# A change to a kernel

A Trainium2 kernel in raw Bass for eight cores. Each change is traced through the code before it is run; then its result is given, and at the end why.

## The inputs

From the reference program:

~~~python
D_MODEL = 1024
BATCH = 1
SEQ = 256
DEPTH = 1
PLE_DIM = 256
MOBA_HEADS = 8
MOBA_HEAD_DIM = 64
MOBA_BLOCK = 256
MOBA_TOPK = 3
MOBA_Q_CHUNK = 32
ROPE_THETA = 500000.0
PARTIAL_ROT = MOBA_HEAD_DIM // 4
MOBA_W = MOBA_HEADS * MOBA_HEAD_DIM
MLA_HEADS = 8
MLA_Q_LORA = 512
MLA_KV_LORA = 256
MLA_NOPE = 64
MLA_ROPE = 32
MLA_V = 64
MLA_QK = MLA_NOPE + MLA_ROPE
MLA_ROPE_THETA = 10000.0
ATTN_Q_BLOCK = 128
PEER_HEADS = 8
PEER_N_KEYS = 128
PEER_N_EXPERTS = PEER_N_KEYS * PEER_N_KEYS
PEER_KEY_DIM = 256
PEER_TOPK = 16
PEER_TOKEN_CHUNK = 128
N_BRANCH = 2
IN_SPLITS = [MOBA_W, 2 * MOBA_W, 3 * MOBA_W, 3 * MOBA_W + MLA_Q_LORA,
             3 * MOBA_W + MLA_Q_LORA + MLA_KV_LORA,
             3 * MOBA_W + MLA_Q_LORA + MLA_KV_LORA + MLA_ROPE,
             3 * MOBA_W + MLA_Q_LORA + MLA_KV_LORA + MLA_ROPE + D_MODEL]
IN_COLS = 3 * MOBA_W + MLA_Q_LORA + MLA_KV_LORA + MLA_ROPE + N_BRANCH * D_MODEL
DEEPNORM_ALPHA = (2.0 * DEPTH) ** 0.25
NEG_INF = -1e30
def setup_inputs(seed: int = 0) -> dict:
    key = jax.random.key(seed)
    ks = jax.random.split(key, 24)
    f32 = jnp.float32
    L, D = DEPTH, D_MODEL
    def nrm(k, shape, scale):
        return jax.random.normal(k, shape, f32) * scale
    return {
        "x": nrm(ks[0], (BATCH, SEQ, D), 1.0),
        "p": nrm(ks[1], (DEPTH, BATCH, SEQ, PLE_DIM), 1.0),
        "w_in": nrm(ks[2], (L, D, IN_COLS), D ** -0.5),
        "b_gates": nrm(ks[3], (L, N_BRANCH, D), 0.02),
        "mla_q_norm": 1.0 + nrm(ks[4], (L, MLA_Q_LORA), 0.02),
        "w_q_up": nrm(ks[5], (L, MLA_Q_LORA, MLA_HEADS * MLA_QK), MLA_Q_LORA ** -0.5),
        "mla_kv_norm": 1.0 + nrm(ks[6], (L, MLA_KV_LORA), 0.02),
        "w_kv_up": nrm(ks[7], (L, MLA_KV_LORA, MLA_HEADS * (MLA_NOPE + MLA_V)), MLA_KV_LORA ** -0.5),
        "w_branch_moba": nrm(ks[8], (L, MOBA_W, D), MOBA_W ** -0.5),
        "w_branch_mla": nrm(ks[9], (L, MLA_HEADS * MLA_V, D), (MLA_HEADS * MLA_V) ** -0.5),
        "w_out": nrm(ks[10], (L, D, D), D ** -0.5 * DEEPNORM_BETA),
        "ln1_g": 1.0 + nrm(ks[11], (L, D), 0.02),
        "ln1_b": nrm(ks[12], (L, D), 0.02),
        "peer_w_q": nrm(ks[13], (L, D, PEER_HEADS * PEER_KEY_DIM), D ** -0.5),
        "peer_sub_keys": nrm(ks[14], (L, PEER_HEADS, 2, PEER_N_KEYS, PEER_KEY_DIM // 2), (PEER_KEY_DIM // 2) ** -0.5),
        "peer_u": nrm(ks[15], (L, PEER_N_EXPERTS, D), D ** -0.5),
        "peer_v": nrm(ks[16], (L, PEER_N_EXPERTS, D), DEEPNORM_BETA),
        "w_ple_proj": nrm(ks[17], (L, PLE_DIM, D), PLE_DIM ** -0.5 * DEEPNORM_BETA),
        "w_ple_gate": nrm(ks[18], (L, D, D), D ** -0.5),
        "b_ple_gate": nrm(ks[19], (L, D), 0.02),
        "ln2_g": 1.0 + nrm(ks[20], (L, D), 0.02),
        "ln2_b": nrm(ks[21], (L, D), 0.02),
    }
def setup_inputs(seed=0):
    import zlib
    import numpy as np
    out = dict(_drawn_inputs(seed))
    spreads = {}
    factors = {'b_gates': 8.0,
     'mla_q_norm': 7.383,
     'mla_kv_norm': 5.68,
     'b_ple_gate': 30.446,
     'ln2_g': 8.792,
     'ln2_b': 8.126}
    for name, (base, spread) in spreads.items():
        noise = np.random.default_rng([zlib.crc32(name.encode()), seed]).standard_normal(out[name].shape)
        drawn = base * np.exp(spread * noise) if base else spread * noise
        out[name] = __import__('jax').numpy.asarray(drawn.astype(out[name].dtype))
    for name, factor in factors.items():
        out[name] = (out[name] * factor).astype(out[name].dtype)
    return out
~~~

## The kernel

This version passes the check below. Parts that the changes do not touch are left out, as marked.

~~~python
from contextlib import ExitStack
import numpy as np
import concourse.bass as bass
from concourse import mybir
CORES = 8
P = 128
D = 1024
T = 256
NT = T // P
KD = D // P
TC = T // CORES
Q = P // TC
DQ = D // Q
KQ = DQ // P
H = 8
DH = 64
ROT = DH // 4
QLORA, KVLORA, ROPE = 512, 256, 32
DQK = DH + ROPE
W = H * DH
Q0, K0, V0, CQ0, CKV0 = 0, W, 2 * W, 3 * W, 3 * W + QLORA
GATE0 = CKV0 + KVLORA + ROPE
CKR = KVLORA + ROPE
KL, KK, KW = QLORA // P, KVLORA // P, W // P
PH, NK, DKH, TK = 8, 128, 128, 16
HP = 2 * PH
HQ = HP // Q
PLE = 256
KP = PLE // P
EXPERTS = NK * NK
WARM, WARM_FROM = 3, 24
GATHERS = PH * TK // Q
SLOTS = 8
EXPERTS_FROM = (0, TK // 2, TK)
PLE_EARLY = 3
WE = 4
HALVES = 2
HC = DQ // HALVES
PROJ_BANKS = (2, 6)
ROUTE_BANKS = ((4, 5, 6), (0, 1, 3))
ALPHA = 2.0 ** 0.25
LN_EPS, RMS_EPS = 1e-5, 1e-6
NEG = -1e30
LOWEST = -3.0e38
F32 = mybir.dt.float32
U32 = mybir.dt.uint32
ALU = mybir.AluOpType
ACT = mybir.ActivationFunctionType
AX_X = mybir.AxisListType.X
C_ID, C_TOK, C_IOTA, C_POS, C_ROPE = 0, P, P + TC, P + TC + TK, P + TC + TK + 1
ROPE_W = 2 * ROT + 2 * ROPE
OWN = NT
C_QN = C_ROPE + (NT + 1) * ROPE_W
C_KVN = C_QN + KL
C_P = C_KVN + KK
C_COLS = C_P + KP * TC
R_GATE, R_LN1, R_PLE, R_LN2 = 0, 2, 4, 5
ROWS = 7
R_POS, R_SEL = ROWS * DQ, ROWS * DQ + T
ROW_CHUNKS = R_SEL // 512
KB = 1024
class Steps:
    def __init__(self, sem):
        self.sem = sem
        self.n = 0
    def done(self, ins):
        ins.then_inc(self.sem, 1)
        self.n += 1
    def wait(self, eng):
        eng.wait_ge(self.sem, self.n)
def memory(nc):
    m = {}
    base = -(-nc.sbuf_base // 32) * 32
    def put(name, shape, off, dt=F32):
        m[name] = nc.alloc_sbuf_tensor_at(name, shape, dt, offset=base + off)
        return off + -(-int(np.prod(shape[1:])) * 4 // 32) * 32
# ... lines 77 to 94 left out
    put("w_ple_gate", [P, KD, D], d)
    for s in range(SLOTS):
        half = SLOTS // 2
        put(f"uv{s}", [P, 2 * D], (b if s < half else a) + s % half * 2 * D * 4)
    o = put("consts", [P, C_COLS], d + 32 * KB)
# ... lines 100 to 168 left out
WIDE = ("w_k", "w_q", "w_v", "w_cq", "w_gate0", "w_gate1", "w_br", "w_out", "pwq0", "pwq1")
BLOCKS = ("w_ple_gate", "w_ple_proj")
GAP = 1024
PIECES = {"head": 2, "rows4": 1, "consts": 1, "w_k": 2, "w_q": 1, "w_v": 2, "w_cq": 1, "w_kv_up": 1, "w_q_up": 1,
          "w_gate0": 1, "w_gate1": 1, "w_br": 2, "w_out": 4, "subk": 1, "pwq0": 4, "pwq1": 4, "w_ple_gate": KD,
          "w_ple_proj": HALVES * KP}
SIGNALS = (
# ... lines 176 to 184 left out
def rope(nc, dve, dv, src, dst, tmp, table, heads, rot, done):
    half = rot // 2
    cos = table[:, 0:rot].unsqueeze(1).to_broadcast([P, heads, rot])
    sin = table[:, rot:2 * rot].unsqueeze(1).to_broadcast([P, heads, rot])
    a, b = (tmp[:, i, 0:heads * rot].rearrange("p (h d) -> p h d", d=rot) for i in range(2))
    dv.done(nc.vector.tensor_tensor(a, src, cos, ALU.mult))
    dv.done(nc.vector.tensor_tensor(b[:, :, 0:half], src[:, :, half:rot], sin[:, :, 0:half], ALU.mult))
    dv.done(nc.vector.tensor_tensor(b[:, :, half:rot], src[:, :, 0:half], sin[:, :, half:rot], ALU.mult))
    dv.wait(dve)
    done.done(nc.vector.tensor_tensor(dst, a, b, ALU.add))
    done.wait(dve)
def program(nc, io):
# ... lines 197 to 209 left out
    with ExitStack() as ctx:
        ps = [ctx.enter_context(nc.psum_tensor(f"bank{b}", [P, 512], F32)) for b in range(8)]
        s = {n: ctx.enter_context(nc.semaphore(n)) for n in SIGNALS}
        loaded = {n: [ctx.enter_context(nc.semaphore(f"{n}_piece{i}_in")) for i in range(count)] for n, count in PIECES.items()}
        uv_in = [ctx.enter_context(nc.semaphore(f"uv_slot{i}_in")) for i in range(SLOTS)]
        block = ctx.enter_context(nc.Block())
        def tile(bank, c, a, b):
            return ps[bank][c * TC:(c + 1) * TC, a:b]
        def cut(x, c):
            return x[:, c * TC:(c + 1) * TC]
        def arrived(eng, name, k=0):
            steps = m[name].shape[1] // PIECES[name]
            if k % steps == 0:
                eng.wait_ge(loaded[name][k // steps], 16)
        @block.sync
        def _(sp):
            def load(name, pieces=None):
                steps = m[name].shape[1] // PIECES[name]
                for i in range(PIECES[name]) if pieces is None else pieces:
                    k = slice(i * steps, (i + 1) * steps)
                    sp.dma_start(m[name][:, k], io[name][:, k]).then_inc(loaded[name][i], 16)
# ... lines 231 to 251 left out
        def _(pool):
            def gather(dst, table, index, arrived):
                pool.indirect_dma_start(out=dst, out_offset=None, in_=table, in_offset=bass.IndirectOffsetOnAxis(ap=index, axis=0)
                                        ).then_inc(arrived, 16)
            for g in range(GATHERS):
                if g in EXPERTS_FROM:
                    pool.wait_ge(s["experts_ready"], EXPERTS_FROM.index(g) + 1)
                if g >= SLOTS:
                    pool.wait_ge(s["values_done"], g - SLOTS + 1)
                else:
                    pool.wait_ge(s["pq_full"], g // (SLOTS // 2) + 1)
                gather(m[f"uv{g % SLOTS}"][:], io["uv"], m["expert"][:, g:g + 1], uv_in[g % SLOTS])
            for k in range(PLE_EARLY, KD):
                pool.dma_start(m["w_ple_gate"][:, k], io["w_ple_gate"][:, k]).then_inc(loaded["w_ple_gate"][k], 16)
# ... lines 266 to 268 left out
        def _(pe):
            def all_tokens(name, bank, full):
                cols = m[name].shape[2]
                for k in range(KD):
                    arrived(pe, name, k)
                    for n in range(NT):
                        last = nc.tensor.matmul(ps[bank + n][:, 0:cols], m["xT"][:, k, n * P:(n + 1) * P],
                                                m[name][:, k, :], start=(k == 0), stop=(k == KD - 1))
                last.then_inc(full, 1)
            def quartered(bank, at, cols, stationary, name, first=True, begin=0, steps=None, between=None):
                steps = m[name].shape[1] if steps is None else steps
                for k in range(steps):
                    arrived(pe, name, begin + k)
                    for c in range(Q):
                        last = nc.tensor.matmul(tile(bank, c, at, at + cols), stationary(k),
                                                m[name][:, begin + k, c * cols:(c + 1) * cols],
                                                start=(first and k == 0), stop=(k == steps - 1))
                    if between and k < steps - 1:
                        between(k)
                return last
            def turn(bank, at, x, width=P):
                return nc.tensor.transpose(ps[bank][0:width, at:at + P], x, ident)
# ... lines 291 to 410 left out
            def repeat(c):
                nc.tensor.matmul(ps[(2, 7)[c // 2]][:, c % 2 * DQ:(c % 2 + 1) * DQ], m["select"][:, c].rearrange("p j t -> p (j t)"),
                                 m["h"][:], start=True, stop=True).then_inc(s["hrep_full"], 1)
# ... lines 414 to 435 left out
            def keep_warm(cols):
                nc.tensor.matmul(ps[3][:, 256:256 + cols], ident, m["h_rep"][:, 0:cols], start=True, stop=True)
            for g in range(GATHERS):
                pe.wait_ge(s["diag_ready"], g + 1)
                for c in range(Q):
                    last = nc.tensor.matmul(tile(7, c, 0, DQ), m["w_diag"][:, g % WE, :],
                                            m[f"uv{g % SLOTS}"][:, D + c * DQ:D + (c + 1) * DQ],
                                            start=(g == 0), stop=(g == GATHERS - 1))
                last.then_inc(s["values_done"], 1)
# ... lines 445 to 473 left out
            def copy(dst, src):
                return nc.scalar.activation(dst, src, ACT.Copy)
            def spread(i, z, centred, var_part, var_full, std_ready):
                nc.scalar.activation(warm[:, 0:1], ident[:, 0:1], ACT.Sqrt)
                act.wait_ge(centred, 1)
                nc.scalar.activation(m["squared"][:], z, ACT.Square, accum_out=squares[:, i:i + 1]).then_inc(var_part, 1)
                act.wait_ge(var_full, 1)
                nc.scalar.activation(root[:, i:i + 1], ps[0][:, 2:3], ACT.Sqrt, bias=ln_eps).then_inc(std_ready, 1)
# ... lines 482 to 543 left out
            copy(m["mergedT"][:].rearrange("p i t -> p (i t)"), ps[6][:, 0:DQ]).then_inc(s["mergedT_ready"], 1)
            spread(0, m["z"][:], s["centred"], s["var_part"], s["var_full"], s["std_ready"])
            act.wait_ge(s["hT_full"], 1)
            copy(m["hT"][:].rearrange("p i t -> p (i t)"), ps[1][:, 0:DQ]).then_inc(s["hT_ready"], 1)
            for e, (pq, turned, _) in enumerate(ROUTE_BANKS):
                two = slice(2 * e, 2 * e + 2)
                act.wait_ge(s["pq_full"], e + 1)
                copy(m["pq"][:, two, :].rearrange("p i d -> p (i d)"), ps[pq][:, 0:2 * DKH]).then_inc(s["pq_ready"], 1)
                act.wait_ge(s["pqT_full"], e + 1)
                copy(m["pqT"][:, two, :].rearrange("p i d -> p (i d)"), ps[turned][:, 0:2 * P]).then_inc(s["pqT_ready"], 1)
                act.wait_ge(s["hrep_full"], 2 * e + 2)
                copy(m["h_rep"][:, e * 512:(e + 1) * 512], ps[(2, 7)[e]][:, :]).then_inc(s["hrep_ready"], 1)
            act.wait_ge(s["gate_in"], 1)
            for e in range(2):
                last = nc.scalar.activation(m["ex"][:, e, :], m["best"][:, e, :], ACT.Exp, bias=nbest[:, e:e + 1],
                                            accum_out=total[:, e:e + 1])
            last.then_inc(s["gate_exp"], 1)
            for g in range(GATHERS):
                act.wait_ge(s["dot_ready"], g + 1)
                nc.scalar.activation(m["act_gelu"][:, g:g + 1], m["act"][:, g:g + 1], ACT.Gelu).then_inc(s["gelu_ready"], 1)
            nc.scalar.activation(warm[:, 1:2], ident[:, 0:1], ACT.Sigmoid)
            act.wait_ge(s["rT_full"], 1)
            copy(m["rT"][:, 0, :], ps[1][:, 0:P]).then_inc(s["rT_even"], 1)
            act.wait_ge(s["logits_full"], 1)
            nc.scalar.activation(m["ple"][:], ps[4][:, 0:DQ], ACT.Sigmoid).then_inc(s["ple_sig"], 1)
            nc.scalar.activation(warm[:, 0:1], ident[:, 0:1], ACT.Sqrt)
            for i in range(HALVES):
                half = slice(i * HC, (i + 1) * HC)
                act.wait_ge(s["mean2_part"], i + 1)
                nc.scalar.activation(m["squared"][:, half], m["z2"][:, half], ACT.Square,
                                     accum_out=squares2[:, i:i + 1]).then_inc(s["var2_part"], 1)
            act.wait_ge(s["bias2_ready"], 1)
            act.wait_ge(s["var2_full"], 1)
            nc.scalar.activation(root[:, 1:2], ps[3][:, 0:1], ACT.Sqrt, bias=var_bias).then_inc(s["std2_ready"], 1)
        @block.vector
        def _(dve):
            dv = Steps(s["dve_step"])
            ckv_ready, k_roped, q_roped, qm_roped = (Steps(x) for x in (s["ckv_ready"], s["k_roped"], s["q_roped"], s["qm_roped"]))
            def table(which, rot):
                o = C_ROPE + which * ROPE_W + (0 if rot == ROT else 2 * ROT)
                return m["consts"][:, o:o + 2 * rot]
            def scale_and_shift(i, z, gain, std_ready, out, done):
                dv.done(nc.vector.tensor_tensor(out, z, rows[:, gain, :], ALU.mult))
                dve.wait_ge(std_ready, 1)
                dv.done(nc.vector.reciprocal(root[:, i:i + 1], root[:, i:i + 1]))
                dv.wait(dve)
                nc.vector.scalar_tensor_tensor(out=out, in0=out, scalar=root[:, i:i + 1], in1=rows[:, gain + 1, :],
                                               op0=ALU.mult, op1=ALU.add).then_inc(done, 1)
            nc.vector.memset(rms_eps, RMS_EPS)
            nc.vector.memset(ln_eps, LN_EPS)
            for name in ("qz", "qnz", "qrT"):
                nc.vector.memset(m[name][:], 0.0)
            nc.vector.memset(m["krT"][:], 0.0).then_inc(s["zeroed"], 1)
            arrived(dve, "consts")
            nc.vector.tensor_copy(m["select"][:], ident.rearrange("p (c t) -> p c t", c=Q).unsqueeze(2).to_broadcast([P, Q, Q, TC]))
            nc.vector.tensor_scalar(m["avg"][:].rearrange("p (j t) -> p j t", j=Q), tok.unsqueeze(1).to_broadcast([P, Q, TC]),
                                    1.0 / D, None, ALU.mult)
            dve.wait_ge(s["rows_ready"], ROW_CHUNKS)
            nc.vector.tensor_scalar(m["mask"][:], ps[3 + ROW_CHUNKS][:, R_POS % 512:R_POS % 512 + T],
                                    m["consts"][:, C_POS:C_POS + 1], NEG, ALU.is_gt, ALU.mult).then_inc(s["consts_made"], 1)
            dve.wait_ge(s["ckv_root"], 1)
            dv.done(nc.vector.reciprocal(rs, rs))
            dv.wait(dve)
            for n in range(NT):
                dv.done(nc.vector.tensor_scalar(m["ckv"][:, n, 0:KVLORA], ps[n][:, 0:KVLORA], rs[:, n:n + 1], None, ALU.mult))
                rope(nc, dve, dv, ps[n][:, KVLORA:CKR].unsqueeze(1), m["ckv"][:, n, KVLORA:CKR].unsqueeze(1), m["rope_tmp"],
                     table(n, ROPE), 1, ROPE, ckv_ready)
            for n in range(NT):
                dve.wait_ge(s["k_copied"], n + 1)
                x = m["k"][:, n, :].rearrange("p (h d) -> p h d", d=DH)[:, :, 0:ROT]
                rope(nc, dve, dv, x, x, m["rope_tmp"], table(n, ROT), H, ROT, k_roped)
            dve.wait_ge(s["ckvT_full"], 1)
            nc.vector.tensor_tensor(m["ckvT"][:], ps[0][:, :].rearrange("p (k t) -> p k t", t=T),
                                    m["consts"][:, C_KVN:C_KVN + KK].unsqueeze(2).to_broadcast([P, KK, T]),
                                    ALU.mult).then_inc(s["ckvT_ready"], 1)
            dve.wait_ge(s["q_copied"], 1)
            x = m["q"][:].rearrange("p (h d) -> p h d", d=DH)[:, :, 0:ROT]
            rope(nc, dve, dv, x, x, m["rope_tmp"], table(OWN, ROT), 2, ROT, q_roped)
            dve.wait_ge(s["cq_root"], 1)
            dv.done(nc.vector.reciprocal(cq_rs, cq_rs))
            dve.wait_ge(s["cqT_full"], 1)
            nc.vector.tensor_tensor(m["cqT"][:].rearrange("p (c t) -> p c t", c=Q),
                                    ps[7][:, P:2 * P].rearrange("p (c t) -> p c t", c=Q),
                                    m["consts"][:, C_QN:C_QN + KL].unsqueeze(2).to_broadcast([P, KL, TC]),
                                    ALU.mult).then_inc(s["cqT_ready"], 1)
            dv.wait(dve)
            dve.wait_ge(s["qup_full"], 1)
            qm_roped.done(nc.vector.tensor_scalar(m["qm"][:], ps[7][:, 2 * P:2 * P + 2 * DQK], cq_rs, None, ALU.mult))
            qm_roped.wait(dve)
            x = m["qm"][:, P:2 * DQK].rearrange("p (e d) -> p e d", e=2)
            rope(nc, dve, dv, x, x, m["rope_tmp"], table(OWN, ROPE), 2, ROPE, qm_roped)
            for i in range(4):
                b, e = divmod(i, 2)
                dve.wait_ge(s["scores_full"], b + 1)
                dv.done(nc.vector.tensor_tensor_reduce(
                    out=m["probs"][:, i, :], in0=ps[4 + b][:, e * T:(e + 1) * T], in1=m["mask"][:],
                    scale=(DH ** -0.5, DQK ** -0.5)[b], scalar=LOWEST, op0=ALU.add, op1=ALU.max, accum_out=mx[:, i:i + 1]))
                dv.wait(dve)
                nc.vector.tensor_scalar(nmx[:, i:i + 1], mx[:, i:i + 1], -1.0, None, ALU.mult).then_inc(s["nmax_ready"], 1)
            dve.wait_ge(s["gate_full"], 1)
            nc.vector.tensor_tensor(m["sig"][:, 0, :], ps[2][:, 0:DQ], rows[:, R_GATE, :], ALU.add).then_inc(s["gate_biased"], 1)
            dve.wait_ge(s["probs_ready"], 4)
            dv.done(nc.vector.reciprocal(rden, den))
            dv.wait(dve)
            for b in range(2):
                dve.wait_ge(s["y_full"], b + 1)
                for e in range(2):
                    i = 2 * b + e
                    nc.vector.tensor_scalar(m["y"][:, b, e * DH:(e + 1) * DH], ps[b][:, e * DH:(e + 1) * DH],
                                            rden[:, i:i + 1], None, ALU.mult).then_inc(s["y_ready"], 1)
            dve.wait_ge(s["gate_full"], 2)
            nc.vector.tensor_tensor(m["sig"][:, 1, :], ps[3][:, 0:DQ], rows[:, R_GATE + 1, :], ALU.add).then_inc(s["gate_biased"], 1)
            for b in range(2):
                dve.wait_ge(s["sig_ready"], b + 1)
                dve.wait_ge(s["branch_full"], b + 1)
                dv.done(nc.vector.tensor_tensor(m["sig"][:, b, :], ps[4 + b][:, 0:DQ], m["sig"][:, b, :], ALU.mult))
            dv.wait(dve)
            nc.vector.tensor_tensor(m["z"][:], m["sig"][:, 0, :], m["sig"][:, 1, :], ALU.add).then_inc(s["merged_ready"], 1)
            dve.wait_ge(s["mix_full"], 1)
            nc.vector.scalar_tensor_tensor(out=m["z"][:], in0=m["x_own"][:], scalar=ALPHA, in1=ps[7][:, 0:DQ], op0=ALU.mult,
                                           op1=ALU.add, accum_out=sums[:, 0:1]).then_inc(s["mean_part"], 1)
            dve.wait_ge(s["mean_full"], 1)
            nc.vector.tensor_scalar(m["z"][:], m["z"][:], ps[0][:, 0:1], None, ALU.subtract).then_inc(s["centred"], 1)
            dve.wait_ge(s["centred"], 1)
            scale_and_shift(0, m["z"][:], R_LN1, s["std_ready"], m["h"][:], s["h_ready"])
            def top16(pairs):
                for src, _, vals, _ in pairs:
                    dv.done(nc.vector.max(vals[:, 0:8], src))
                dv.wait(dve)
                for src, rest, vals, idx in pairs:
                    dv.done(nc.vector.match_replace(rest, vals[:, 0:8], src, LOWEST))
                    dv.done(nc.vector.max_index(idx[:, 0:8], vals[:, 0:8], src))
                dv.wait(dve)
                for _, rest, vals, _ in pairs:
                    dv.done(nc.vector.max(vals[:, 8:16], rest))
                dv.wait(dve)
                for _, rest, vals, idx in pairs:
                    dv.done(nc.vector.max_index(idx[:, 8:16], vals[:, 8:16], rest))
                dv.wait(dve)
            def name_experts(e, lo, hi):
                n, these = hi - lo, slice(lo, hi)
                dv.done(nc.vector.tensor_scalar(m["bab"][:, e, 0, these], m["bpos"][:, e, these], 4, None, ALU.logical_shift_right))
                dv.done(nc.vector.tensor_scalar(m["bab"][:, e, 1, these], m["bpos"][:, e, these], TK - 1, None, ALU.bitwise_and))
                dv.wait(dve)
                dv.done(nc.vector.tensor_copy(m["babf"][:, e, :, these], m["bab"][:, e, :, these]))
                dv.wait(dve)
                grid = [P, 2, n, TK]
                eq = m["eq"][:, e, 0:2 * n, :].rearrange("p (s k) a -> p s k a", s=2)
                dv.done(nc.vector.tensor_tensor(eq, m["babf"][:, e, :, these].unsqueeze(3).to_broadcast(grid),
                                                iota16.unsqueeze(1).unsqueeze(1).to_broadcast(grid), ALU.is_equal))
                dv.wait(dve)
                dv.done(nc.vector.tensor_tensor(eq, eq, m["topf"][:, 2 * e:2 * e + 2, :].unsqueeze(2).to_broadcast(grid), ALU.mult))
                dv.wait(dve)
                dv.done(nc.vector.tensor_reduce(m["key"][:, e, :, these], eq, AX_X, ALU.add))
                dv.wait(dve)
                nc.vector.scalar_tensor_tensor(out=m["expert"][:, e * TK + lo:e * TK + hi], in0=m["key"][:, e, 0, these],
                                               scalar=float(NK), in1=m["key"][:, e, 1, these], op0=ALU.mult,
                                               op1=ALU.add).then_inc(s["experts_ready"], 1)
            for e in range(2):
                dve.wait_ge(s["sims_full"], e + 1)
                two = slice(2 * e, 2 * e + 2)
                top16([(ps[ROUTE_BANKS[e][2]][:, i * NK:(i + 1) * NK], m["sims2"][:, 2 * e + i, :], m["topv"][:, 2 * e + i, :],
                        m["topi"][:, 2 * e + i, :]) for i in range(2)])
                dv.done(nc.vector.tensor_copy(m["topf"][:, two, :], m["topi"][:, two, :]))
                grid = [P, TK, TK]
                dv.done(nc.vector.tensor_tensor(m["cand"][:, e, :].rearrange("p (a b) -> p a b", a=TK),
                                                m["topv"][:, 2 * e, :].unsqueeze(2).to_broadcast(grid),
                                                m["topv"][:, 2 * e + 1, :].unsqueeze(1).to_broadcast(grid), ALU.add))
                dv.wait(dve)
                cand, cand2, best, bpos = m["cand"][:, e, :], m["cand2"][:, e, :], m["best"][:, e, :], m["bpos"][:, e, :]
                if e == 0:
                    for lo in (0, TK // 2):
                        these = slice(lo, lo + TK // 2)
                        dv.done(nc.vector.max(best[:, these], cand2 if lo else cand))
                        dv.wait(dve)
                        dv.done(nc.vector.max_index(bpos[:, these], best[:, these], cand2 if lo else cand))
                        dv.wait(dve)
                        name_experts(e, lo, lo + TK // 2)
                        if lo == 0:
                            dv.done(nc.vector.match_replace(cand2, best[:, these], cand, LOWEST))
                            dv.wait(dve)
                else:
                    top16([(cand, cand2, best, bpos)])
                    name_experts(e, 0, TK)
            nc.vector.tensor_scalar(nbest, m["best"][:, :, 0], -1.0, None, ALU.mult).then_inc(s["gate_in"], 1)
            dve.wait_ge(s["gate_exp"], 1)
            dv.done(nc.vector.reciprocal(inverse, total))
            dv.wait(dve)
            for e in range(2):
                dv.done(nc.vector.tensor_scalar(m["gates"][:, e * TK:(e + 1) * TK], m["ex"][:, e, :], inverse[:, e:e + 1],
                                                None, ALU.mult))
            dv.wait(dve)
            def diagonal(g):
                dve.wait_ge(s["gelu_ready"], g + 1)
                if g >= WE:
                    dve.wait_ge(s["values_done"], g - WE + 1)
                nc.vector.tensor_scalar(m["w_diag"][:, g % WE, :], tok, m["act_gelu"][:, g:g + 1], m["gates"][:, g:g + 1],
                                        ALU.mult, ALU.mult).then_inc(s["diag_ready"], 1)
            dve.wait_ge(s["hrep_ready"], 2)
            for g in range(GATHERS):
                dve.wait_ge(uv_in[g % SLOTS], 16 * (g // SLOTS + 1))
                u = m[f"uv{g % SLOTS}"][:, 0:D]
                nc.vector.scalar_tensor_tensor(out=u, in0=u, scalar=1.0, in1=m["h_rep"][:], op0=ALU.mult, op1=ALU.mult,
                                               accum_out=m["act"][:, g:g + 1]).then_inc(s["dot_ready"], 1)
                if g:
                    diagonal(g - 1)
            diagonal(GATHERS - 1)
            dve.wait_ge(s["values_done"], GATHERS)
            nc.vector.scalar_tensor_tensor(out=m["r"][:], in0=m["h"][:], scalar=ALPHA, in1=ps[7][:, 0:DQ],
                                           op0=ALU.mult, op1=ALU.add).then_inc(s["r_ready"], 1)
            dve.wait_ge(s["rT_full"], 2)
            nc.vector.tensor_copy(m["rT"][:, 1, :], ps[5][:, 0:P]).then_inc(s["rT_odd"], 1)
            dve.wait_ge(s["ple_sig"], 1)
            dve.wait_ge(s["r_ready"], 1)
            for i in range(HALVES):
                half = slice(i * HC, (i + 1) * HC)
                dve.wait_ge(s["proj_full"], i + 1)
                dv.done(nc.vector.tensor_tensor(m["z2"][:, half], m["ple"][:, half], ps[PROJ_BANKS[i]][:, 0:HC], ALU.mult))
                dv.wait(dve)
                nc.vector.scalar_tensor_tensor(out=m["z2"][:, half], in0=m["z2"][:, half], scalar=1.0, in1=m["r"][:, half],
                                               op0=ALU.mult, op1=ALU.add, accum_out=sums2[:, i:i + 1]).then_inc(s["mean2_part"], 1)
            dve.wait_ge(s["mean2_full"], 1)
            dv.done(nc.vector.tensor_scalar(mean_neg, ps[0][:, 0:1], -1.0, None, ALU.mult))
            dv.wait(dve)
            nc.vector.scalar_tensor_tensor(out=var_bias, in0=ps[0][:, 0:1], scalar=mean_neg, in1=ln_eps, op0=ALU.mult,
                                           op1=ALU.add).then_inc(s["bias2_ready"], 1)
            dve.wait_ge(s["mean2_part"], HALVES)
            dv.done(nc.vector.scalar_tensor_tensor(out=m["y_out"][:], in0=m["z2"][:], scalar=ps[0][:, 0:1], in1=rows[:, R_LN2, :],
                                                   op0=ALU.subtract, op1=ALU.mult))
            dve.wait_ge(s["std2_ready"], 1)
            dv.done(nc.vector.reciprocal(root[:, 1:2], root[:, 1:2]))
            dv.wait(dve)
            nc.vector.scalar_tensor_tensor(out=m["y_out"][:], in0=m["y_out"][:], scalar=root[:, 1:2], in1=rows[:, R_LN2 + 1, :],
                                           op0=ALU.mult, op1=ALU.add).then_inc(s["out_ready"], 1)
def token_order(core):
    return np.roll(np.arange(T), -core * TC)
def constants(core):
    c = np.zeros((P, C_P), np.float32)
    c[:, C_ID:C_ID + P] = np.eye(P, dtype=np.float32)
    order = token_order(core)
    own = np.tile(order[:TC], Q)
    c[:, C_POS] = own
    c[:, C_TOK:C_TOK + TC] = np.tile(np.eye(TC, dtype=np.float32), (Q, 1))
    c[:, C_IOTA:C_IOTA + TK] = np.arange(TK)
    for n, pos in enumerate([order[:P], order[P:], own]):
        o = C_ROPE + n * ROPE_W
        for rot, theta in ((ROT, 500000.0), (ROPE, 10000.0)):
            inv = np.power(np.float32(theta), -np.arange(0, rot, 2, dtype=np.float32) / np.float32(rot))
            ang = pos.astype(np.float32)[:, None] * inv[None, :].astype(np.float32)
            cos, sin = np.cos(ang), np.sin(ang)
            c[:, o:o + 2 * rot] = np.concatenate([cos, cos, -sin, sin], axis=1)
            o += 2 * rot
    return c
def kernel(**inputs):
    import concourse.bacc as bacc
    from concourse.bass_utils import run_bass_kernel_spmd
    i = {k: np.asarray(v) for k, v in inputs.items()}
    def tall(w):
        return w.reshape(-1, P, w.shape[1]).transpose(1, 0, 2)
    x, w_in = i["x"][0], i["w_in"][0]
    q_up = i["w_q_up"][0].reshape(QLORA, Q, 2, DQK)
    q_up = np.concatenate([q_up[..., :DH].reshape(QLORA, Q, 2 * DH), q_up[..., DH:].reshape(QLORA, Q, 2 * ROPE)], axis=2)
    kv_up = i["w_kv_up"][0].reshape(KVLORA, H, 2, DH).transpose(0, 2, 1, 3)
    pwq = tall(i["peer_w_q"][0]).reshape(P, KD, Q, 2, 2 * DKH)
    ple_proj = tall(i["w_ple_proj"][0]).reshape(P, KP, Q, HALVES, HC).transpose(0, 3, 1, 2, 4)
    row = [i["b_gates"][0][0], i["b_gates"][0][1]] + [i[n][0] for n in ("ln1_g", "ln1_b", "b_ple_gate", "ln2_g", "ln2_b")]
    shared = {
        "w_k": tall(w_in[:, K0:K0 + W]),
        "w_q": tall(w_in[:, Q0:Q0 + W]),
        "w_cq": tall(w_in[:, CQ0:CQ0 + QLORA]),
        "w_v": tall(w_in[:, V0:V0 + W]),
        "w_gate0": tall(w_in[:, GATE0:GATE0 + D]),
        "w_gate1": tall(w_in[:, GATE0 + D:GATE0 + 2 * D]),
        "w_q_up": tall(q_up.reshape(QLORA, H * DQK)),
        "w_kv_up": tall(kv_up.reshape(KVLORA, 2 * W)),
        "w_br": np.concatenate([tall(i["w_branch_moba"][0]), tall(i["w_branch_mla"][0])], axis=1),
        "w_out": tall(i["w_out"][0]),
        "pwq0": pwq[:, :, :, 0].reshape(P, KD, D),
        "pwq1": pwq[:, :, :, 1].reshape(P, KD, D),
        "subk": i["peer_sub_keys"][0].reshape(HP, NK, DKH).transpose(2, 0, 1),
        "w_ple_proj": ple_proj.reshape(P, HALVES * KP, Q * HC),
        "w_ple_gate": tall(i["w_ple_gate"][0]),
        "uv": np.concatenate([i["peer_u"][0], i["peer_v"][0]], axis=1),
    }
    rows = np.stack(row).reshape(ROWS, Q, DQ).transpose(1, 0, 2).reshape(Q, ROWS * DQ)
    groups = np.repeat(np.eye(Q, dtype=np.float32), TC, axis=1)
    norms = [i["mla_q_norm"][0].reshape(KL, P).T, i["mla_kv_norm"][0].reshape(KK, P).T]
    wide = {n: shared[n].shape for n in WIDE}
    for n in WIDE:
        shared[n] = np.pad(shared[n].reshape(P, -1), ((0, 0), (0, GAP)))
    for n in BLOCKS:
        shared[n] = shared[n].transpose(1, 0, 2)
    shared = {n: np.ascontiguousarray(a) for n, a in shared.items()}
    feeds = []
    for core in range(CORES):
        t = slice(core * TC, (core + 1) * TC)
        const = constants(core)
        const[:, C_QN:C_P] = np.concatenate(norms, axis=1)
        own = {"head": np.concatenate([tall(x[token_order(core)].T), tall(w_in[:, CKV0:CKV0 + CKR])], axis=2),
               "consts": np.concatenate([const, tall(i["p"][0, 0][t].T).reshape(P, KP * TC)], axis=1),
               "rows4": np.concatenate([rows, np.tile(token_order(core).astype(np.float32), (Q, 1)), groups], axis=1)}
        feeds.append({f"{n}_dram": np.ascontiguousarray(a) for n, a in {**shared, **own}.items()})
    nc = bacc.Bacc("TRN2", target_bir_lowering=False, num_devices=1)
    io = {}
    for name, a in feeds[0].items():
        short, shape = name[:-len("_dram")], a.shape
        if short in wide:
            shape = wide[short]
        ap = nc.dram_tensor(name, a.shape, mybir.dt.from_np(a.dtype), kind="ExternalInput").ap()
        if short in wide:
            ap = ap[:, 0:shape[1] * shape[2]].rearrange("p (k d) -> p k d", k=shape[1])
        if short in BLOCKS:
            ap = ap.rearrange("k p d -> p k d")
        io[short] = ap
    io["out"] = nc.dram_tensor("out_dram", (P, DQ), F32, kind="ExternalOutput").ap()
    program(nc, io)
    r = run_bass_kernel_spmd(nc, feeds, core_ids=list(range(CORES)))
    out = np.stack([r.results[c]["out_dram"] for c in range(CORES)])
    return np.ascontiguousarray(out.reshape(CORES, Q, TC, DQ).transpose(0, 2, 1, 3)).reshape(1, T, D)
~~~

## The check

Each version is built for the chip and then run in the instruction-level simulator with its race detector on. The run must end, and the outputs must be finite and agree with the reference within bounds. A version can fail by a data race, a semaphore race, a deadlock, NaN or inf, wrong values, a read of memory that it has not written, or a refusal by the build. The simulator fills memory that was never written with NaN and refuses most reads of bytes that still belong to an earlier tile.

## Change 1, to the kernel above

~~~diff
--- before.py
+++ after.py
@@ -741,11 +741,13 @@
                                         ALU.mult, ALU.mult).then_inc(s["diag_ready"], 1)
             dve.wait_ge(s["hrep_ready"], 2)
             for g in range(GATHERS):
+                if g >= SLOTS:
+                    diagonal(g - 1)
                 dve.wait_ge(uv_in[g % SLOTS], 16 * (g // SLOTS + 1))
                 u = m[f"uv{g % SLOTS}"][:, 0:D]
                 nc.vector.scalar_tensor_tensor(out=u, in0=u, scalar=1.0, in1=m["h_rep"][:], op0=ALU.mult, op1=ALU.mult,
                                                accum_out=m["act"][:, g:g + 1]).then_inc(s["dot_ready"], 1)
-                if g:
+                if 0 < g < SLOTS:
                     diagonal(g - 1)
             diagonal(GATHERS - 1)
             dve.wait_ge(s["values_done"], GATHERS)
~~~

### Trace

1. The diff has two hunks, both inside the DVE loop `for g in range(GATHERS)`. Hunk a adds `if g >= SLOTS: diagonal(g - 1)` ahead of the `uv_in` wait. Hunk b narrows the trailing `if g:` to `if 0 < g < SLOTS:`. The buffers touched include `w_diag`, `act_gelu`, `gates`, `uv*`, `act`; the semaphores are `gelu_ready`, `values_done`, `diag_ready`, `dot_ready`, `uv_in`. No shape, address or operand changes.

2. Count of diagonals. `GATHERS = PH * TK // Q`, with TC = 32 and Q = 4, gives 32; SLOTS = 8 and WE = 4.
   - g=0: dot 0 and no diagonal. g=1: dot 1, diagonal 0. g=7: dot 7, diagonal 6.
   - g=8: diagonal 7, dot 8. g=20: diagonal 19, dot 20. g=31: diagonal 30, dot 31.
   - After the loop comes `diagonal(GATHERS - 1)`, which is 31.
   
   Each of 0..31 is built once, in rising order, so `diag_ready` reaches 32. The seam between g=7 and g=8 neither skips nor repeats one.

3. Can diagonal(g-1), now ahead of dot g, wait for something that dot g must produce? It waits `gelu_ready >= g`. ACT increments that for index g-1 after `act.wait_ge(s["dot_ready"], g + 1)` with its own index, so dots 0..g-1 suffice. At g=8, `gelu_ready >= 8` needs `dot_ready >= 8`, met by dots 0..7. At g=31 it needs 31, met by dots 0..30. No cycle arises here.

4. The second wait in `diagonal(x)` is `values_done >= x - WE + 1`. For x=7 it asks 4; PE reaches 4 after `diag_ready >= 4`, and diagonals 0..3 were issued by g=4. For x=30 it asks 27, needing diagonals 0..26. These are all earlier on the DVE queue.

5. Does a gather now wait on a later diagonal? Gather 8 waits `values_done >= 1`, which needs diagonal 0. Gather 31 waits for 24, which needs diagonals 0..23. DVE's wait for slot 31 % 8 = 7 follows diagonal 30, so all those are already issued. Slot 0 at g=8 waits for 32, slot 7 at g=31 for 64. The chain always points back.

6. Slot reuse: could gather g+8 overwrite `uv` while dot g is still writing `out=u`? The gather needs `values_done >= g+1`, hence `diag_ready >= g+1`, hence gelu g, which waits for dot g's completion increment. For g=8 and gather 16: values 8 need diagonal 8, issued at the head of g=9 after dot 8. The chain is complete in either issue order. It also places the DVE's `uv_in` wait before the next gather's increments on that semaphore, so only one gather per slot is in flight.

7. PE reads the value half `D..2D` of slot g after only `diag_ready >= g+1`. Does diagonal g still follow the arrival wait for gather g? Yes: the wait is in iteration g and diagonal g opens iteration g+1 (or closes it for g<7), and the final one follows iteration 31. That cover survives.

8. `w_diag` has four places. Diagonal 8 writes place 0 after `values_done >= 5`, so matmuls 0..4 have finished reading, place 0's reader 4 included. The guard is inside `diagonal` and moved with it.

9. New DVE neighbours: diagonal(g-1), then dot g, with a semaphore wait between. Diagonal writes `w_diag`; dot writes the `u` half and `act[:, g]`. Neither reads the other's output. The Trainium skill's vector page says the drain does not make a same-engine read-after-write safe, so this matters: diagonal's one close input, `act_gelu[:, g-1]`, comes from ACT and is waited for; `gates` was closed by `dv.wait(dve)` before the loop. The last pair is dot 31 then diagonal 31, again waiting for `gelu_ready >= 32`.

10. ACT reads `act` column g-1 while dot g may write column g: distinct bytes, and now in fact ordered for g >= 8. Bank 7 is written only by the PE chain; DVE reads it after `values_done >= 32`. PE accumulation still runs 0..31 with `start` at 0. Parts of the PE loop after `values_done` and some of the SP and Pool code are left out; nothing printed there ties a diagonal to a later dot.

11. Arithmetic is untouched; the move mainly makes DVE wait for the gelu before the next dot. The riskiest new order is diagonal(g-1) ahead of dot g at the g=8 seam, closed by ACT's `dot_ready` wait for g-1 being met by dots already issued. The forecast is a pass, at some cost in overlap.

Verdict before the run: it passes the check (chance of passing: 96 in 100).

### Result

The version passed the check. It also gave the right result on a Trainium2 chip.

## Why change 1 passed

A near version deadlocked:

~~~text
DeadlockException: Deadlock detected!
simulate(): machine quiescent with 35 timeline(s) still parked — deadlock:
  core 0 I-1031: parked on SemWait { wait: SyncWait { sync_type: semaphore, id: 189, ant_name: Some("diag_ready"), wait_mode: sem_ge_imm, wait_value: Some(32), wait_reg: None }, receive_overhead_ns: 29 }
  core 0 I-1281: parked on SemWait { wait: SyncWait { sync_type: semaphore, id: 135, ant_name: Some("rT_full"), wait_mode: sem_ge_imm, wait_value: Some(1), wait_reg: None }, receive_overhead_ns: 8 }
[cut]
~~~

From that version to this one:

~~~diff
--- before.py
+++ after.py
@@ -748,5 +748,5 @@
                 nc.vector.scalar_tensor_tensor(out=u, in0=u, scalar=1.0, in1=m["h_rep"][:], op0=ALU.mult, op1=ALU.mult,
                                                accum_out=m["act"][:, g:g + 1]).then_inc(s["dot_ready"], 1)
-                if 0 < g < SLOTS - 1:
+                if 0 < g < SLOTS:
                     diagonal(g - 1)
             diagonal(GATHERS - 1)
~~~

The rule comes from the code. `diagonal(g)` is the only increment of `diag_ready` in the loop, and PE waits for `g + 1` over 32 trips, so all 32 diagonals must be built, in order.

The fragile place is the seam where the call moves from the tail of a trip to its head. At g=7 the tail guard `if 0 < g < SLOTS:` builds diagonal 6. At g=8 the head guard `if g >= SLOTS:` builds diagonal 7. The tail gives 0..6, the head 7..30, the last call 31: 7 + 24 + 1 = 32.

With `if 0 < g < SLOTS - 1:` the tail stops at g=6 and diagonal 6 is never built. `diag_ready` ends at 31, and the message shows I-1031 parked on 32, which is PE's wait at its last trip. I-1281, on `rT_full` at 1, is likely ACT's `act.wait_ge(s["rT_full"], 1)`, stuck downstream: DVE needs `values_done` at 32 before it makes `r`.

Placing a diagonal ahead of the dot closes no cycle. Diagonal g-1 needs `gelu_ready` at g, hence `dot_ready` at g, which dots 0..g-1 supply. Its `values_done` wait needs only diagonals up to g-5.

The trace in hindsight. The forecast was right. Step 2 decided it by counting the seam: "g=7: dot 7, diagonal 6", which is the very diagonal the near version loses, then diagonal 7 at g=8. Steps 3 to 5 correctly show that the new order waits only for earlier work.

Step 1 says that the diff has two hunks; it prints one hunk with two edits, which changes nothing in the argument. Step 6 is loosely worded: "values 8 need diagonal 8" holds for the value matmuls of index 8, not for a count of 8. Gather 16 waits for `values_done` at 16 - 8 + 1 = 9, which is the step's own `g+1`, and the ninth count is the one that needs diagonal 8. Its conclusion about slot reuse stands.

Step 10 rested partly on left-out PE, SP and Pool lines. The simulator pass settles its doubt about a hidden tie there for the checker, and the separate chip run gave the right result.

To carry over. When a call in a software-pipelined loop moves between the tail and the head of a trip at a threshold, list the indices built on both sides of the seam and compare the total increments with the consumer's last wait. Then check that each moved wait is met by work already issued.
